# A change to a kernel

A Trainium2 kernel in raw Bass. Each change is traced through the code before it is run; then its result is given, and at the end why.

## The inputs

From the reference program:

~~~python
D_MODEL = 1024
BATCH = 1
SEQ = 512
DEPTH = 1
DEC_BATCH = 1
DEC_SEQ = 64
PAST_LEN = 128
CHUNK = 64
GLA_HEADS = 4
GLA_DK = D_MODEL // (2 * GLA_HEADS)
GLA_DV = D_MODEL // GLA_HEADS
GLA_RANK = 16
GLA_GATE_TAU = 16.0
DSA_HEADS = 8
DSA_KV_HEADS = 2
DSA_HEAD_DIM = 64
IDX_HEADS = 4
IDX_DIM = 64
IDX_SCALE = (IDX_HEADS * IDX_DIM) ** -0.5
TOPK_MAX = 256
QUERY_BLOCK = 128
FFN_DIM = 2816
CONV_W = 3
EPS = 1e-6
IN_SIZES = (GLA_HEADS * GLA_DK, GLA_HEADS * GLA_DK, GLA_HEADS * GLA_DV, GLA_RANK, GLA_HEADS * GLA_DV,
            DSA_HEADS * DSA_HEAD_DIM, DSA_KV_HEADS * DSA_HEAD_DIM, DSA_KV_HEADS * DSA_HEAD_DIM,
            IDX_HEADS * IDX_DIM, IDX_DIM, IDX_HEADS, 2 * D_MODEL)
D_IN = sum(IN_SIZES)
kernel_name = 'gla_dsa_convffn_stream_step'
_drawn_inputs = setup_inputs
def setup_inputs(seed: int = 0) -> dict:
    key = jax.random.key(seed)
    ks = jax.random.split(key, 24)
    nrm = jax.random.normal
    f32 = jnp.float32
    G, hd = DSA_KV_HEADS, DSA_HEAD_DIM
    def gain(k, n):
        return 1.0 + 0.02 * nrm(k, (DEPTH, n), f32)
    return {
        'x_prompt': nrm(ks[0], (BATCH, SEQ, D_MODEL), f32),
        'x_sample': nrm(ks[1], (DEC_BATCH, DEC_SEQ, D_MODEL), f32),
        'cache_k': nrm(ks[2], (DEPTH, DEC_BATCH, PAST_LEN, G, hd), f32),
        'cache_v': nrm(ks[3], (DEPTH, DEC_BATCH, PAST_LEN, G, hd), f32),
        'cache_k_idx': nrm(ks[4], (DEPTH, DEC_BATCH, PAST_LEN, IDX_DIM), f32),
        'state_gla': nrm(ks[5], (DEPTH, DEC_BATCH, GLA_HEADS, GLA_DK, GLA_DV), f32),
        'state_ffn_conv': nrm(ks[6], (DEPTH, DEC_BATCH, CONV_W - 1, 2 * FFN_DIM), f32),
        'attn_pre_norm': gain(ks[7], D_MODEL),
        'w_in': nrm(ks[8], (DEPTH, D_MODEL, D_IN), f32) * D_MODEL ** -0.5,
        'w_gla_gate_up': nrm(ks[9], (DEPTH, GLA_RANK, GLA_HEADS * GLA_DK), f32) * GLA_RANK ** -0.5,
        'b_gla_gate': 0.1 * nrm(ks[10], (DEPTH, GLA_HEADS * GLA_DK), f32),
        'gla_head_norm': gain(ks[11], GLA_DV),
        'w_branch_gla': nrm(ks[12], (DEPTH, GLA_HEADS * GLA_DV, D_MODEL), f32) * (GLA_HEADS * GLA_DV) ** -0.5,
        'w_branch_dsa': nrm(ks[13], (DEPTH, DSA_HEADS * hd, D_MODEL), f32) * (DSA_HEADS * hd) ** -0.5,
        'w_out': nrm(ks[14], (DEPTH, D_MODEL, D_MODEL), f32) * D_MODEL ** -0.5,
        'attn_post_norm': gain(ks[15], D_MODEL),
        'ffn_pre_norm': gain(ks[16], D_MODEL),
        'w_up': nrm(ks[17], (DEPTH, D_MODEL, 2 * FFN_DIM), f32) * D_MODEL ** -0.5,
        'conv_w': nrm(ks[18], (DEPTH, CONV_W, 2 * FFN_DIM), f32) * CONV_W ** -0.5,
        'conv_b': 0.02 * nrm(ks[19], (DEPTH, 2 * FFN_DIM), f32),
        'w_down': nrm(ks[20], (DEPTH, FFN_DIM, D_MODEL), f32) * FFN_DIM ** -0.5,
        'ffn_post_norm': gain(ks[21], D_MODEL),
    }
def setup_inputs(seed=0):
    import zlib
    import numpy as np
    out = dict(_drawn_inputs(seed))
    spreads = {}
    factors = {'gla_head_norm': 3.579,
     'attn_post_norm': 3.464,
     'ffn_pre_norm': 2.861,
     'conv_b': 3.493,
     'ffn_post_norm': 4.74}
    for name, (base, spread) in spreads.items():
        noise = np.random.default_rng([zlib.crc32(name.encode()), seed]).standard_normal(out[name].shape)
        drawn = base * np.exp(spread * noise) if base else spread * noise
        out[name] = __import__('jax').numpy.asarray(drawn.astype(out[name].dtype))
    for name, factor in factors.items():
        out[name] = (out[name] * factor).astype(out[name].dtype)
    return out
~~~

## The kernel

This version passes the check below. Parts that the changes do not touch are left out, as marked.

~~~python
from contextlib import ExitStack
import concourse.bass as bass
from concourse import mybir
F32 = mybir.dt.float32
F32R = mybir.dt.float32r
U32 = mybir.dt.uint32
ACT = mybir.ActivationFunctionType
ALU = mybir.AluOpType
P = 128
D = 1024
KD = D // P
SEQ = 512
DEC = 64
PAST = 128
T = DEC + SEQ
HALF = T // 2
CHUNK = 64
GH, DK, DV = 4, 128, 256
RANK = 16
TAU = 16.0
QH, KVH, HD = 8, 2, 64
# ... lines 22 to 32 left out
TILES = 5
# ... lines 34 to 120 left out
GLA_STEPS = [(s, t) for t in range(TILES) for s in "ab"]
# ... lines 122 to 124 left out
AT_GLA = ATT_SLOTS[-1] + 1
AT_NORM = AT_GLA + len(GLA_STEPS) + 2
def plan_aux():
    aux = {}
    def put(s, op):
        aux.setdefault(s, []).append(op)
    put(2, ("keyt", 0))
    put(AT_IDX - 1, ("isplit", 0))
    for i in range(len(IDX_TILES)):
        if i + 1 < len(IDX_TILES):
            put(AT_IDX + i, ("isplit", i + 1))
        put(AT_IDX + i, ("idx", i))
    put(ATT_SLOTS[NATT] + 1, ("past", 0))
    put(AT_ATT - 1, ("qsplit", 0))
    for n, s in enumerate(ATT_SLOTS):
        put(s, ("att", n))
    for i in range(len(GLA_STEPS)):
        put(AT_GLA + i + (i > 0), ("gla", i))
    put(0, ("coef", 0))
# ... lines 144 to 152 stand in the diff
    while n < len(rounds):
        if SLOTS[s - 1].kind != "z":
            room += 1000 if s < AT_IDX + len(IDX_TILES) else 1600 if s < AT_ATT else ATT_ROOM
        while n < len(rounds) and AT_IDX + rounds[n][0] < s and room > 0:
            put(s, ("topk", rounds[n:n + 1]))
            room -= 2 * width(IDX_TILES[rounds[n][0]]) + 220
# ... lines 159 to 163 left out
    for n, s_ in enumerate(SLOTS):
        if s_.kind == "z":
            put(n, ("soft", s_.i))
            put(n + 1, ("scan", s_.i))
            put(n + 2, ("decay", s_.i))
            put(n + 3, ("apply", s_.i))
# ... lines 170 to 175 left out
OUT_PLAN = [("split", OUT0 + 1), ("split", OUT0 + 2), ("evac", 1, 0), ("evac", 1, 1), ("evac", 1, 2), ("split", OUT0 + 3),
            ("evac", 3, 0), ("residual", 0), ("evac", 3, 1), ("residual", 1), ("norm", 0), ("evac", 3, 2), ("residual", 2),
            ("norm", 1), ("split", OUT0 + 4), ("turned", 0), ("split", OUT0 + 5), ("norm", 2), ("evac", 5, 0), ("evac", 5, 1),
# ... lines 179 to 182 left out
def layer_kernel(nc, A, O):
# ... lines 184 to 186 left out
    with ExitStack() as ctx:
        base = (nc.sbuf_base + 63) // 64 * 64
        def at(name, shape, dtype, offset):
            size = 4
            for d in shape[1:]:
                size *= d
            assert base + offset + size <= nc.sbuf_usable_end, name
            return nc.alloc_sbuf_tensor_at(name, shape, dtype, offset=base + offset)
        def sem(name):
            return ctx.enter_context(nc.semaphore(name))
        ps = ctx.enter_context(nc.psum_tensor("ps", [P, 8, 512], F32))
# ... lines 198 to 204 left out
        ones = at("ones", [P, P], F32, o + 512)
        cmask = at("cmask", [P, GH, P], F32, o + 1024)
        restart = at("restart", [P, T], F32, o + 3072)
        cols = at("cols", [P, 288], F32, o + 5376)
        small = at("small", [P, 128], F32, o + 6528)
        ebl = at("ebl", [P, GH, NCH], F32, o + 7040)
# ... lines 211 to 215 left out
        ghi = at("ghi", [P, KD, T], F32R, o)
        qk = at("qk", [P, 2 * GH, T], F32, o + 20480)
        gq, gk, got = qk[:, 0:GH, :], qk[:, GH:2 * GH, :], qk
        gates_in = at("gates_in", [P, 4, T], F32, o + 20480)
        gpost = at("gpost", [P, D], F32, o + 20480 + 9216)
        gffn = at("gffn", [P, D], F32, o + 20480 + 9216 + 4096)
        o1 = o + 38912
        izr = at("izr", [P, 2, PAST + T], F32R, o1)
        iqt = at("iqt", [P, 2, T], F32, o1 + 5632)
        krem = at("krem", [P, GH, T], F32, o1)
        k_hi = at("k_hi", [P, KVH, PAST + T], F32R, o1 + 10240)
        k_idx = at("k_idx", [P, TILES, 256], F32, o1 + 15872)
# ... lines 228 to 235 stand in the diff
        o2 = o1 + 29856
        aqt = at("aqt", [P, 4, T], F32, o2)
# ... lines 238 to 243 stand in the diff
        o3 = o2 + 28928
        score = [at(f"score{i}", [P, width(tt)], F32, o3 + off)
                 for i, (tt, off) in enumerate(zip(IDX_TILES, (0, 768, 1792, 3328)))]
        bias0 = at("bias0", [P, P], F32, o3 + 5376)
        lg = at("lg", [P, 3, 512], F32, o3 + 5888)
        pt = at("pt", [P, 2, 512], F32, o3 + 12032)
# ... lines 250 to 252 left out
        scm = at("scm", [P, GH, P], F32, o3)
        krem_t = at("krem_t", [P, GH, P], F32, o3 + 2048)
        k_left = at("k_left", [P, GH, P], F32, o3 + 4096)
        k_cross = at("k_cross", [P, GH, P], F32, o3 + 6144)
        q_tile = at("q_tile", [P, GH, P], F32, o3 + 8192)
        dlo = at("dlo", [P, 4, T], F32R, o3)
        silu_in = at("silu_in", [P, 2, T], F32, o3 + 10240)
# ... lines 260 to 278 left out
        wsq, wsum, wfirst, eps = small[:, 56:66], small[:, 68:73], small[:, 76:81], small[:, 84:85]
        table_probe = small[:, 88:89]
        ebl_tile = small[:, 96:96 + GH * TILES].rearrange("p (h t) -> p h t", h=GH)
        col_gate, col_hn = cols[:, 88:92], cols[:, 92:94]
        cw0, cw1, cw2, cbias = cols[:, 0:44], cols[:, 44:88], cols[:, 96:140], cols[:, 140:184]
        cstate = cols[:, 184:272]
# ... lines 285 to 290 stand in the diff
        consts_ready = sem("consts_ready")
        coefs_turned, coefs_ready = sem("coefs_turned"), sem("coefs_ready")
        stats_primed = sem("stats_primed")
        sumsq_ready, root_ready, xn_ready = sem("sumsq_ready"), sem("root_ready"), sem("xn_ready")
        x_turned, xhi_ready, xlo_ready = sem("x_turned"), sem("xhi_ready"), sem("xlo_ready")
        kv_done, kv_copied, keys_turned, keys_ready = sem("kv_done"), sem("kv_copied"), sem("keys_turned"), sem("keys_ready")
        keys_hi, q_hi_ready, q_ready = sem("keys_hi"), sem("q_hi_ready"), sem("q_ready")
        unit_done, unit_free = sem("unit_done"), [sem("unit_free0"), sem("unit_free1")]
        tanh_ready, stage_saved = sem("tanh_ready"), [sem("stage_saved0"), sem("stage_saved1")]
        dots_done, relu_ready, scored = sem("dots_done"), sem("relu_ready"), sem("scored")
        logits_done, masked, probs_ready = sem("logits_done"), sem("masked"), sem("probs_ready")
        probs_turned, pt_ready, pv_done, o_scaled = sem("probs_turned"), sem("pt_ready"), sem("pv_done"), sem("o_scaled")
        o_turned, o_ready = sem("o_turned"), sem("o_ready")
        soft_ready, diff_ready = sem("soft_ready"), sem("diff_ready")
        decay_exp, decay_used = sem("decay_exp"), sem("decay_used")
        gla_a, gla_b = sem("gla_scores_done"), sem("gla_tile_done")
# ... lines 307 to 314 stand in the diff
        merged, mhi_ready, mlo_ready = sem("merged"), sem("mhi_ready"), sem("mlo_ready")
        posts_loaded, x_reloaded = sem("posts_loaded"), sem("x_reloaded")
        wide_done, wide_squared, wide_free, first_half, yroot_ready, x1_ready = (
            sem("wide_done"), sem("wide_squared"), sem("wide_free"), sem("first_half"), sem("yroot_ready"), sem("x1_ready"))
        x1_sq, xroot_ready, xn2_ready = sem("x1_sq"), sem("xroot_ready"), sem("xn2_ready")
        x2_turned, x2hi_ready, x2lo_ready, x1_saved = sem("x2_turned"), sem("x2hi_ready"), sem("x2lo_ready"), sem("x1_saved")
        h_ready, rim_ready, taps_done, ca_ready, gelu_ready, u_ready, uhi_ready, ulo_ready, tails_saved = (
            sem("h_ready"), sem("rim_ready"), sem("taps_done"), sem("ca_ready"), sem("gelu_ready"), sem("u_ready"), sem("uhi_ready"), sem("ulo_ready"), sem("tails_saved"))
        tails_turned, tails_ready, gfin_loaded = sem("tails_turned"), sem("tails_ready"), sem("gfin_loaded")
        x1_loaded = [sem(f"x1_loaded{b}") for b in range(4)]
        tables_in, sample_low, sample_summed = sem("tables_in"), sem("sample_low"), sem("sample_summed")
        out_ready, stored, y_stored = sem("out_ready"), sem("stored"), sem("y_stored")
        w_in, w_up, w_down = A["w_in"][0], A["w_up"][0], A["w_down"][0]
# ... lines 328 to 396 left out
        def _(sp):
            def load_x(tt):
                src = A["x_sample"][0] if tt == 0 else A["x_prompt"][0, P * (tt - 1):P * tt, :]
                sp.dma_start(x_tok[0:rows(tt), tt, :], src).then_inc(x_loaded[tt], 16)
            def load(p):
                if p >= 2:
                    sp.wait_ge(lo_ready, p - 1)
                for d, s in panel_loads(p):
                    sp.dma_start(d, s).then_inc(raw_loaded[p % 2], 16)
            load_x(0)
            sp.dma_start(gpre[:, :], A["attn_pre_norm"][0].partition_broadcast(P)).then_inc(gpre_loaded, 16)
            load_x(1)
            for p in range(UP0 + 2):
                load(p)
                if p == 0:
                    for tt in range(2, TILES):
                        load_x(tt)
                if p == 1:
                    ck, cv = A["cache_k"][0, 0], A["cache_v"][0, 0]
                    sp.dma_start(cache[:, 0, :], ck.rearrange("s g d -> s (g d)")).then_inc(cache_loaded, 16)
# ... lines 417 to 424 stand in the diff
                    sp.wait_ge(lo_ready, UP0 + j - 1)
                    for d, s in up_loads(j, up_slot(r)):
                        sp.dma_start(d, s).then_inc(raw_loaded[up_slot(r)], 16)
            for p in range(DOWN0, NP):
                load(p)
            sp.wait_ge(x1_saved, 16 * TILES)
            sp.wait_ge(h_ready, 2 * KF)
            for tt in range(TILES):
                if tt == 2:
                    sp.wait_ge(ulo_ready, KF)
                    sp.wait_ge(tails_saved, 4 * KF)
                if tt == TILES - 1:
                    sp.wait_ge(out_ready, 1)
                sp.dma_start(x1_back[tt % 4][0:rows(tt), :], x1_dram[tt, 0:rows(tt)]).then_inc(x1_loaded[tt % 4], 16)
            for tt in range(TILES - 2):
                store_result(sp, tt)
            store_result(sp, TILES - 2)
            store_result(sp, TILES - 1)
            sp.wait_ge(y_stored, 16 * TILES)
            sp.wait_ge(stored, 16 * (8 + 2))
        @block.gpsimd
        def _(pool):
# ... lines 447 to 451 left out
            cwt = A["conv_w"][0].rearrange("j (b p) -> j b p", p=P)
            cst = A["state_ffn_conv"][0, 0].rearrange("j (b p) -> j b p", p=P)
# ... lines 454 to 457 left out
            for r, n, t, src in ((0, nb, 0, cwt[0]), (nb, nb, 0, cwt[1]),
                                 (2 * nb, 4, 0, A["b_gla_gate"][0].rearrange("(b p) -> b p", p=P)),
                                 (2 * nb + 4, 2, 0, A["gla_head_norm"].rearrange("l (b p) -> (l b) p", p=P)),
                                 (0, nb, 1, cwt[2]), (nb, nb, 1, A["conv_b"][0].rearrange("(b p) -> b p", p=P)),
                                 (0, nb, 2, cst[0]), (nb, nb, 2, cst[1])):
                pool.dma_start(coef_rows[r:r + n, t, :], src).then_inc(coefs_loaded, 16)
            nc.gpsimd.memset(ones[:, :], 1.0).then_inc(consts_ready, 1)
            link(nc.gpsimd.memset(cmask[:, :, :], 1.0))
            nc.gpsimd.affine_select(out=cmask[:, :, :], in_=cmask[:, :, :], compare_op=ALU.is_ge, fill=0.0, base=0,
# ... lines 467 to 474 stand in the diff
            pool.wait_ge(kv_copied, TILES)
            kp, vp, ip = (O[n][0, 0].rearrange("(t p) g d -> p t (g d)", p=P) if n != "kidx_p" else
                          O[n][0, 0].rearrange("(t p) d -> p t d", p=P) for n in ("k_p", "v_p", "kidx_p"))
            pool.dma_start(kp, k_idx[:, 1:TILES, 0:128]).then_inc(stored, 16)
            pool.dma_start(ip, k_idx[:, 1:TILES, 128:192]).then_inc(stored, 16)
            pool.dma_start(O["k_s"][0, 0].rearrange("s g d -> s (g d)"), k_idx[0:DEC, 0, 0:128]).then_inc(stored, 16)
# ... lines 481 to 484 left out
            for s, slot in enumerate(SLOTS):
# ... lines 486 to 490 left out
                for op, n in AUX.get(s, []):
                    if op == "past":
                        pool.wait_ge(logits_done, NATT)
                        pool.dma_start(state[:, 0, :, :], A["state_gla"][0, 0].rearrange("h d v -> d h v")).then_inc(past_loaded, 16)
                        nc.gpsimd.memset(state[:, 1, :, :], 0.0).then_inc(pads_zero, 1)
                    if op == "gla":
                        step, tt = GLA_STEPS[n]
                        if n == 0:
                            pool.wait_ge(o_ready, len(ATT_TILES))
                            nc.gpsimd.memset(scm[:, :, :], 0.0).then_inc(pads_zero, 1)
                            nc.gpsimd.memset(krem_t[:, :, :], 0.0).then_inc(pads_zero, 1)
                            pool.wait_ge(decay_used, 3 * GH)
                        elif step == "a":
# ... lines 504 to 506 left out
                            nc.gpsimd.tensor_tensor(q_tile[:, :, CHUNK:P], gq[:, :, b:b + CHUNK],
                                                    ebl[:, :, 2 * tt - 1:2 * tt].to_broadcast([P, GH, CHUNK]), ALU.mult).then_inc(q_scaled, 1)
                        if step == "b" and tt + 1 < TILES:
# ... lines 510 to 512 left out
                            nc.gpsimd.tensor_tensor(k_left[:, :, 0:CHUNK], krem[:, :, a:b],
                                                    ebl[:, :, 2 * tt + 2:2 * tt + 3].to_broadcast([P, GH, CHUNK]), ALU.mult).then_inc(k_scaled, 1)
# ... lines 515 to 517 left out
                    if op == "square":
# ... lines 519 to 522 left out
                        else:
                            pool.wait_ge(head_out, n)
# ... lines 525 to 531 left out
            pool.wait_ge(glo_ready, GH)
            for q in range(KD):
# ... lines 534 to 539 left out
                if q == 0:
                    pool.dma_start(gpost[:, :], A["attn_post_norm"][0].partition_broadcast(P)).then_inc(posts_loaded, 16)
                    pool.dma_start(gffn[:, :], A["ffn_pre_norm"][0].partition_broadcast(P)).then_inc(posts_loaded, 16)
# ... lines 543 to 551 left out
            for i in range(2):
                for h in (ha, hb):
                    nc.gpsimd.memset(h[:, i, 2 + DEC:4 + DEC], 0.0).then_inc(pads_zero, 1)
# ... lines 555 to 571 left out
            pool.dma_start(gfin[:, :], A["ffn_post_norm"][0].partition_broadcast(P)).then_inc(gfin_loaded, 16)
# ... lines 573 to 576 left out
        def _(act):
# ... lines 578 to 582 left out
            def split(p):
# ... lines 584 to 589 left out
                nc.scalar.activation(whi[:, p % 2, 0:n], raw[:, p % 2, 0:n], ACT.Copy).then_inc(hi_ready, 1)
# ... lines 591 to 596 left out
            def square(tt):
# ... lines 598 to 601 left out
            def root(tt):
                nc.scalar.activation(rstd[:, tt:tt + 1], ssq[:, tt:tt + 1], ACT.Sqrt, scale=1.0 / D, bias=eps).then_inc(root_ready, 1)
            def turned(tt):
                for kh in range(2):
# ... lines 606 to 608 left out
                    nc.scalar.activation(xhi[:, 4 * kh:4 * kh + 4, tok(tt).start:tok(tt).start + n],
                                         ps[:, 5 + t % 3, :].rearrange("p (k c) -> p k c", k=4)[:, :, 0:n], ACT.Copy).then_inc(xhi_ready, 1)
# ... lines 611 to 621 left out
            for tt in range(TILES):
# ... lines 623 to 625 left out
                nc.scalar.activation(v_low[:, tt, :], ps[:, tt, 192:340], ACT.Copy).then_inc(kv_copied, 1)
            def copy_unit(slot):
# ... lines 628 to 632 left out
                if slot.kind == "aq":
                    nc.scalar.activation(feat(aqt[:, i, :]), src, ACT.Copy).then_inc(free, 1)
                elif slot.kind == "iq":
                    nc.scalar.activation(feat(iqt[:, i, :]), src, ACT.Copy).then_inc(free, 1)
                elif slot.kind == "gq":
                    nc.scalar.activation(feat(gq[:, i, :]), src, ACT.Copy, scale=DK ** -0.5).then_inc(free, 1)
                elif slot.kind == "gk":
                    nc.scalar.activation(feat(gk[:, i, :]), src, ACT.Copy).then_inc(free, 1)
                elif slot.kind == "gv":
                    t0 = slot.part // 2 * 2
                    n = slot.part - t0 + 1
                    nc.scalar.activation(v_tok[:, t0:t0 + n, 256 * i:256 * i + 256], ps[:, pair:pair + n, 0:256],
                                         ACT.Copy).then_inc(free, 1)
                elif slot.kind == "z":
                    if i >= 1:
                        act.wait_ge(decay_used, 3 * i)
                    nc.scalar.activation(feat(tmp[:, 0, :]), src, ACT.Identity, bias=col_gate[:, i:i + 1]).then_inc(free, 1)
                else:
# ... lines 651 to 653 left out
                    nc.scalar.activation(feat(stage[:, n % 2, :]), src, ACT.Tanh, scale=0.5)\
                        .then_inc(tanh_ready if slot.kind == "gr" else free, 1)
            def query_hi(t, g):
                tt = ATT_TILES[t]
                k = rows(tt)
                c = slice(tok(tt).start, tok(tt).start + k)
# ... lines 660 to 665 left out
                half = slice(64 * g, 64 * g + 64)
                nc.scalar.activation(q_split[half, 4 * g:4 * g + 4, 0:k], aqt[half, :, c], ACT.Copy).then_inc(q_hi_ready, 1)
            def aux(op, n):
                if op == "coef":
                    act.wait_ge(coefs_turned, 1)
                    nc.scalar.activation(cols[:, 0:94], ps[:, 7, 0:94], ACT.Copy)
                    nc.scalar.activation(cols[:, 96:272], ps[:, 7, 96:272], ACT.Copy).then_inc(coefs_ready, 1)
                elif op == "keyt":
                    act.wait_ge(keys_turned, 1)
# ... lines 675 to 682 stand in the diff
                            nc.scalar.activation(k_hi[half, g, PAST + DEC:], ps[r, 5, :], ACT.Copy)
                            ins = nc.scalar.activation(k_hi[half, g, 0:PAST + DEC], ps[r, 7, 0:PAST + DEC], ACT.Copy)
                    ins.then_inc(keys_hi, 1)
                elif op == "isplit":
                    c = tok(IDX_TILES[n])
                    if n == 0:
# ... lines 689 to 695 left out
                    nc.scalar.activation(q_split[0:64, f:f + IH:2, :], iqt[0:64, :, c], ACT.Copy)
                    nc.scalar.activation(q_split[64:128, f + 1:f + IH:2, :], iqt[64:128, :, c], ACT.Copy).then_inc(q_hi_ready, 1)
# ... lines 698 to 707 left out
                elif op == "att":
# ... lines 709 to 720 left out
                    if n < NATT:
                        w = width(ATT_TILES[n // QH])
                        act.wait_ge(masked, n + 1)
                        nc.scalar.activation(lg[:, n % 3, 0:w], lg[:, n % 3, 0:w], ACT.Exp, bias=negmax[:, n % 3:n % 3 + 1],
                                             scale=-1.0, accum_out=rowsum[:, n % 4:n % 4 + 1]).then_inc(probs_ready, 1)
# ... lines 726 to 728 left out
                    if m >= 0 and m % QH == QH - 1:
# ... lines 730 to 733 left out
                        nc.scalar.activation(aqt[:, :, tok(tt).start:tok(tt).start + k],
                                             ps[:, 4 + (n + 1) % 2, :].rearrange("p (b c) -> p b c", b=4)[:, :, 0:k], ACT.Copy).then_inc(o_ready, 1)
# ... lines 736 to 741 left out
                elif op == "decay":
                    z, a, b = tmp[:, 0, :], tmp[:, 1, :], tmp[:, 2, :]
                    act.wait_ge(diff_ready, n + 1)
                    nc.scalar.activation(b, b, ACT.Exp, scale=1.0 / TAU).then_inc(decay_exp, 1)
                    nc.scalar.activation(z, a, ACT.Exp, scale=1.0 / TAU).then_inc(decay_exp, 1)
                    link(nc.scalar.activation(ebl[:, n, :], a.rearrange("p (n c) -> p n c", c=CHUNK)[:, :, CHUNK - 1],
                                              ACT.Exp, scale=1.0 / TAU))
                    act.wait_ge(decay_exp, 3 * n + 2)
                    nc.scalar.activation(a, a, ACT.Exp, scale=-1.0 / TAU).then_inc(decay_exp, 1)
                elif op == "gla":
                    step, tt = GLA_STEPS[n]
                    if step == "a":
                        act.wait_ge(gla_a, tt + 1)
                        act.wait_ge(pads_zero, 6)
                        k = rows(tt)
                        nc.scalar.activation(krem_t[0:k, :, :], ps[0:k, 4, :].rearrange("p (h d) -> p h d", h=GH), ACT.Copy)\
                            .then_inc(krem_ready, 1)
                    else:
                        act.wait_ge(gla_b, tt + 1)
                        k = rows(tt)
                        nc.scalar.activation(got[:, :, tok(tt).start:tok(tt).start + k],
                                             ps[:, 6:8, :].rearrange("p a (b c) -> p (a b) c", b=4)[:, :, 0:k], ACT.Copy)\
                            .then_inc(got_copied, 1)
                elif op == "square":
# ... lines 766 to 772 stand in the diff
                        act.wait_ge(head_out, n)
                    nc.scalar.activation(feat(tmp[:, 2, :]), ps[:, 4:6, 0:HALF], ACT.Sqrt, scale=1.0 / DV, bias=eps)\
                        .then_inc(head_root, 1)
                elif op == "gsplit":
                    act.wait_ge(head_out, n + 1)
                    nc.scalar.activation(ghi[:, 2 * n:2 * n + 2, :], got[:, 2 * n:2 * n + 2, :], ACT.Copy).then_inc(ghi_ready, 1)
                elif op == "dsplit":
                    act.wait_ge(stored, 16 * 6)
                    nc.scalar.activation(dhi[:, :, :], aqt[:, :, :], ACT.Copy).then_inc(dhi_ready, 1)
# ... lines 782 to 788 left out
            def branch_split(q, g):
# ... lines 790 to 792 left out
                nc.scalar.activation(whi[:, slot, 0:n], raw[:, slot, 0:n], ACT.Copy).then_inc(hi_ready, 1)
            def merged_hi(q):
                for m in range(2):
                    act.wait_ge(merged, 2 * q + m + 1)
                    nc.scalar.activation(xhi[:, bass.ds(2 * q + m, 1), :], tmp[:, m:m + 1, :], ACT.Copy, scale=0.5)\
# ... lines 798 to 805 left out
            def row_squares(job, t, jk, y):
# ... lines 807 to 811 left out
                if tt == 0:
                    nc.scalar.activation(jk[0:k, 512:1024], ps[DEC:2 * DEC, job.banks[t], :], ACT.Copy).then_inc(sample_low, 1)
# ... lines 814 to 823 left out
            def second_squares(tt):
                act.wait_ge(x1_ready, tt + 1)
                k = rows(tt)
                nc.scalar.activation(junk[0:k, :], x_re[0:k, tt, :], ACT.Square, accum_out=ssq[0:k, tt:tt + 1]).then_inc(x1_sq, 1)
# ... lines 828 to 849 left out
            def up_split(i, r):
# ... lines 851 to 853 left out
                nc.scalar.activation(whi[:, slot, :], raw[:, slot, :], ACT.Copy).then_inc(hi_ready, 1)
            def up_rows(i, r, first=False, down=None):
                j = 2 * i + r
                for g, h in enumerate((ha, hb)):
# ... lines 858 to 864 left out
                    nc.scalar.activation(h[:, r, 4 + HALF:CU], ps[:, pair + 1, 0:HALF], ACT.Copy).then_inc(h_ready, 1)
# ... lines 866 to 872 left out
                nc.scalar.activation(uhi[:, bass.ds(j, 1), :], ca[:, 0:UW].rearrange("p (o c) -> p o c", o=1), ACT.Copy).then_inc(uhi_ready, 1)
# ... lines 874 to 895 left out
        def _(dve):
# ... lines 897 to 901 left out
            def split(p):
# ... lines 903 to 906 left out
                nc.vector.tensor_tensor(wlo[:, p % 2, 0:n], raw[:, p % 2, 0:n], whi[:, p % 2, 0:n].bitcast(F32),
                                        ALU.subtract).then_inc(lo_ready, 1)
# ... lines 909 to 919 left out
            def rest(tt):
                for kh in range(2):
# ... lines 922 to 925 left out
                    nc.vector.tensor_tensor(xlo[:, 4 * kh:4 * kh + 4, c], ps[:, 5 + t % 3, :].rearrange("p (k c) -> p k c", k=4)[:, :, 0:k],
                                            xhi[:, 4 * kh:4 * kh + 4, c].bitcast(F32), ALU.subtract).then_inc(xlo_ready, 1)
# ... lines 928 to 940 left out
            def gla_update(stream, tt):
                for h in range(GH):
                    ins = nc.vector.scalar_tensor_tensor(
                        out=state[:, stream, h, :], in0=state[:, stream, h, :], scalar=ebl_tile[:, h, tt:tt + 1],
                        in1=ps[:, 4 + h // 2, 256 * (h % 2):256 * (h % 2) + 256], op0=ALU.mult, op1=ALU.add)
                ins.then_inc(state_ready, 1)
            def query_lo(t, g):
                tt = ATT_TILES[t]
                k = rows(tt)
                c = slice(tok(tt).start, tok(tt).start + k)
                dve.wait_ge(q_hi_ready, len(IDX_TILES) + 2 * t + g + 1)
                half, other = slice(64 * g, 64 * g + 64), slice(64 - 64 * g, 128 - 64 * g)
                heads = slice(4 * g, 4 * g + 4)
                nc.vector.tensor_tensor(q_split[other, heads, 0:k], aqt[half, :, c], q_split[half, heads, 0:k].bitcast(F32), ALU.subtract)\
                    .then_inc(q_ready, 1)
            def aux(op, n):
                if op == "coef":
# ... lines 958 to 963 stand in the diff
                                            izr[:, 0, 0:PAST + DEC].bitcast(F32), ALU.subtract)
                    for g in range(KVH):
                        r = slice(64 * g, 64 * g + 64)
                        for half in (slice(0, 64), slice(64, 128)):
                            nc.vector.tensor_tensor(k_lo[half, g, PAST + DEC:], ps[r, 5, :], k_hi[r, g, PAST + DEC:].bitcast(F32), ALU.subtract)
                            ins = nc.vector.tensor_tensor(k_lo[half, g, 0:PAST + DEC], ps[r, 7, 0:PAST + DEC],
                                                          k_hi[r, g, 0:PAST + DEC].bitcast(F32), ALU.subtract)
                    ins.then_inc(keys_ready, 1)
                elif op == "isplit":
                    c = tok(IDX_TILES[n])
                    f = IH * (n % 2)
                    dve.wait_ge(q_hi_ready, n + 1)
                    nc.vector.tensor_tensor(q_split[64:128, f:f + IH:2, :], iqt[0:64, :, c],
                                            q_split[0:64, f:f + IH:2, :].bitcast(F32), ALU.subtract)
                    nc.vector.tensor_tensor(q_split[0:64, f + 1:f + IH:2, :], iqt[64:128, :, c],
                                            q_split[64:128, f + 1:f + IH:2, :].bitcast(F32), ALU.subtract).then_inc(q_ready, 1)
                elif op == "qsplit":
                    query_lo(n, 0)
                    query_lo(n, 1)
                elif op == "idx":
# ... lines 984 to 988 left out
                    for h in range(1, IH):
                        dve.wait_ge(relu_ready, 4 * n + h + 1)
                        ins = nc.vector.scalar_tensor_tensor(out=sc[:, :], in0=relus[:, h, 0:w], scalar=iws[:, tt, h:h + 1],
                                                             in1=sc[:, :], op0=ALU.mult, op1=ALU.add)
# ... lines 993 to 1005 left out
                elif op == "att":
                    if n < NATT:
# ... lines 1008 to 1011 left out
                        if n == 0:
                            dve.wait_ge(pads_zero, 3)
                        if n >= 3:
                            dve.wait_ge(probs_turned, n - 2)
                        nc.vector.tensor_tensor_reduce(out=lg[:, n % 3, 0:w], in0=ps[:, 4 + n % 2, 0:w], in1=bias[:, 0:w],
                                                       scale=-HD ** -0.5, scalar=3.0e38, op0=ALU.add, op1=ALU.min,
# ... lines 1018 to 1031 left out
                elif op == "scan":
# ... lines 1033 to 1035 left out
                    link(nc.vector.tensor_tensor_scan(a, restart[:, :], z, 0.0, ALU.mult, ALU.add))
                    ac = a.rearrange("p (n c) -> p n c", c=CHUNK)
                    nc.vector.tensor_tensor(b.rearrange("p (n c) -> p n c", c=CHUNK),
                                            ac[:, :, CHUNK - 1:CHUNK].to_broadcast([P, NCH, CHUNK]), ac, ALU.subtract).then_inc(diff_ready, 1)
                elif op == "apply":
                    z, a, b = tmp[:, 0, :], tmp[:, 1, :], tmp[:, 2, :]
# ... lines 1042 to 1047 left out
                elif op == "gla":
                    step, tt = GLA_STEPS[n]
                    if step == "a":
                        if tt == 0:
                            dve.wait_ge(decay_exp, 3 * GH)
                            nc.vector.tensor_copy(ebl_tile[:, :, 0:1], ebl[:, :, 0:1])
                            link(nc.vector.tensor_tensor(ebl_tile[:, :, 1:TILES], ebl[:, :, 1:NCH:2], ebl[:, :, 2:NCH:2], ALU.mult))
                        dve.wait_ge(gla_a, tt + 1)
                        dve.wait_ge(pads_zero, 6)
                        nc.vector.copy_predicated(scm[:, :, :], cmask[:, :, :].bitcast(U32),
                                                  ps[:, 5, :].rearrange("p (h c) -> p h c", h=GH)).then_inc(sc_masked, 1)
                    else:
                        dve.wait_ge(gla_b, tt + 1)
# ... lines 1061 to 1066 stand in the diff
                    link(nc.vector.reciprocal(rs, rs))
                    dve.wait_ge(silu_loaded, 16 * (n + 1))
                    for d in range(2):
                        y = got[:, 2 * n + d, :]
                        link(nc.vector.tensor_tensor(y, y, rs, ALU.mult))
                        ins = nc.vector.scalar_tensor_tensor(out=y, in0=y, scalar=gnh[:, d:d + 1], in1=silu_in[:, d, :],
                                                             op0=ALU.mult, op1=ALU.mult)
                    ins.then_inc(head_out, 1)
                elif op == "gsplit":
                    dve.wait_ge(ghi_ready, n + 1)
                    nc.vector.tensor_tensor(glo[:, 2 * n:2 * n + 2, :], got[:, 2 * n:2 * n + 2, :],
                                            ghi[:, 2 * n:2 * n + 2, :].bitcast(F32), ALU.subtract).then_inc(glo_ready, 1)
                elif op == "dsplit":
                    dve.wait_ge(dhi_ready, 1)
                    nc.vector.tensor_tensor(dlo[:, :, :], aqt[:, :, :], dhi[:, :, :].bitcast(F32), ALU.subtract).then_inc(dlo_ready, 1)
            for s, slot in enumerate(SLOTS):
                if slot.kind == "gr" and slot.ends:
# ... lines 1084 to 1086 left out
                    nc.vector.scalar_tensor_tensor(out=st, in0=st, scalar=1.0, in1=ps[:, pair:pair + 2, 0:HALF],
                                                   op0=ALU.add, op1=ALU.mult).then_inc(unit_free[slot.unit % 2], 1)
# ... lines 1089 to 1097 left out
            def merge(q, first=False):
                for g in range(2):
                    branch_split(q, g)
                    for m in range(2):
# ... lines 1102 to 1114 left out
                        if g == 1:
                            dve.wait_ge(unit_free[b], (UNITS1 + m) // 2 + 2 * q + 2)
                            f = tmp[:, m, :]
                            nc.vector.tensor_tensor(f, f, tmp[:, 2, :], ALU.add).then_inc(merged, 1)
# ... lines 1119 to 1128 left out
            def wide_copy(job, t, y, gain, low, first):
# ... lines 1130 to 1133 left out
                if tt == 0:
                    dve.wait_ge(sample_low, sample_order(job))
                    nc.vector.tensor_tensor(y[0:k, 0, c], src, low[0:k, 512:1024], ALU.add).then_inc(sample_summed, 1)
# ... lines 1137 to 1139 left out
                if first:
                    h = 2 * tt + job.n
                    nc.vector.tensor_scalar(wfirst[0:k, tt:tt + 1], wsq[0:k, h:h + 1], 1.0 / D, EPS, ALU.mult, ALU.add).then_inc(first_half, 1)
# ... lines 1143 to 1147 left out
            def residual(tt, copied):
                k = rows(tt)
                row_scale(tt, 0, copied)
                nc.vector.scalar_tensor_tensor(out=x_re[0:k, tt, :], in0=y_tok[0:k, tt, :], scalar=wsum[0:k, tt:tt + 1],
                                               in1=x_re[0:k, tt, :], op0=ALU.mult, op1=ALU.add).then_inc(x1_ready, 1)
# ... lines 1153 to 1160 left out
            def second_lo(tt):
                k = rows(tt)
                for kh in range(2):
                    c = slice(tok(tt).start, tok(tt).start + k)
                    dve.wait_ge(x2hi_ready, 2 * tt + kh + 1)
                    nc.vector.tensor_tensor(xlo[:, 4 * kh:4 * kh + 4, c],
                                            ps[:, TURN_BANKS[tt][kh], :].rearrange("p (k c) -> p k c", k=4)[:, :, 0:k],
                                            xhi[:, 4 * kh:4 * kh + 4, c].bitcast(F32), ALU.subtract).then_inc(x2lo_ready, 1)
# ... lines 1169 to 1184 left out
            def up_split(i, r):
                slot = up_slot(r)
                dve.wait_ge(hi_ready, UP0 + 2 * i + r + 1)
                nc.vector.tensor_tensor(wlo[:, slot, :], raw[:, slot, :], whi[:, slot, :].bitcast(F32), ALU.subtract).then_inc(lo_ready, 1)
            def up_conv(i, r, first=False, down=None):
                j = 2 * i + r
                for g, (h, c) in enumerate(((ha, ca), (hb, cb))):
# ... lines 1192 to 1199 left out
                    nc.vector.tensor_scalar(cc, hr[:, 2:CU], cw2[:, b], cbias[:, b], ALU.mult, ALU.add).then_inc(taps_done, 1)
# ... lines 1201 to 1218 left out
            dve.wait_ge(pads_zero, 10)
# ... lines 1220 to 1226 left out
            for q, job in enumerate(DOWN_JOBS):
                if q:
                    split(job.panel + 1)
                if job.last:
                    for t in range(TILES):
# ... lines 1232 to 1234 left out
                        if job.n == 1:
# ... lines 1236 to 1238 left out
                            nc.vector.scalar_tensor_tensor(out=y2_tok[0:k, t, :], in0=y2_tok[0:k, t, :], scalar=wsum[0:k, t:t + 1],
                                                           in1=x1_back[t % 4][0:k, :], op0=ALU.mult, op1=ALU.add).then_inc(out_ready, 1)
        @block.tensor
        def _(pe):
# ... lines 1243 to 1266 left out
            def turn(tt):
                k = rows(tt)
                pe.wait_ge(xn_ready, tt + 1)
                for kh in range(2):
                    t = 2 * tt + kh
                    if t >= 3:
                        pe.wait_ge(xlo_ready, t - 2)
# ... lines 1274 to 1277 left out
            def keys_values(p, tt):
                if tt == 0:
                    open_panel(p)
                pe.wait_ge(xlo_ready, 2 * max(tt, 1) + 2)
# ... lines 1282 to 1292 left out
            def main(slot):
                u = slot.unit
                pair = 2 * (u % 2)
                if slot.opens:
                    open_panel(slot.panel)
                starts = slot.part % 2 == 0
                if starts:
                    unit_waits(pe, u)
                    if u < 2:
# ... lines 1302 to 1308 stand in the diff
                elif slot.kind == "gv":
                    ins = moving_weights(ps[:, pair + slot.part % 2, 0:256], slot.panel, 0, KD, 256, xhi, xlo,
                                         tok(slot.part), True, True)
                else:
                    ins = stationary_weights(ps[:, pair + slot.part, 0:HALF], slot.panel, KD, 256, P * (slot.i % 2),
                                             xhi, xlo, slice(HALF * slot.part, HALF * slot.part + HALF))
                if slot.ends:
                    ins.then_inc(unit_done, 1)
            def state_products(kr, tt):
                for h in range(GH):
# ... lines 1319 to 1321 left out
            def outputs_of_state(stream, q):
                for h in range(GH):
# ... lines 1324 to 1327 left out
            def aux(op, n):
# ... lines 1329 to 1333 left out
                elif op == "keyt":
# ... lines 1335 to 1348 left out
                    pe.transpose(ps[0:RANK, 7, 384:448], v_low[0:DEC, 0, 4:20], i64).then_inc(keys_turned, 1)
                elif op == "idx":
                    tt = IDX_TILES[n]
                    w = width(tt)
                    if n == 0:
                        pe.wait_ge(keys_ready, 1)
# ... lines 1355 to 1408 left out
                elif op == "gla":
                    step, tt = GLA_STEPS[n]
                    stream = 0 if tt == 0 else 1
                    if step == "a":
                        if n == 0:
                            pe.wait_ge(decay_used, 3 * GH)
# ... lines 1415 to 1429 left out
                    else:
# ... lines 1431 to 1436 left out
                        for h in range(GH):
# ... lines 1438 to 1442 left out
                        pe.wait_ge(krem_ready, tt + 1)
                        state_products(krem_t, tt).then_inc(gla_b, 1)
                elif op == "norm":
                    pe.wait_ge(sq_ready, n + 1)
                    if n == 0:
                        pe.wait_ge(state_ready, TILES)
# ... lines 1449 to 1457 stand in the diff
                for op, n in AUX.get(s, []):
                    aux(op, n)
            pe.wait_ge(glo_ready, GH)
            pe.wait_ge(dlo_ready, 1)
            with pe.Fori(0, KD // 2) as q:
                for g in range(2):
                    pe.wait_ge(lo_ready, BRANCH0 + 1 + g + 2 * q)
                    xh, xl, kn = (ghi, glo, KD) if g == 0 else (dhi, dlo, 4)
                    for m in range(2):
                        u = UNITS1 + 2 * g + m
                        pe.wait_ge(unit_free[u % 2], u // 2 + 2 * q)
                        for j in range(2):
                            ins = stationary_weights(ps[:, 2 * (u % 2) + j, 0:HALF], BRANCH0 + g, kn, 256, P * m, xh, xl,
                                                     slice(HALF * j, HALF * j + HALF))
# ... lines 1472 to 1556 left out
def kernel(**inputs):
# ... lines 1558 to 1561 left out
    arrays, A, O = {}, {}, {}
    for name in _INS:
        a = np.ascontiguousarray(inputs[name])
        arrays[f"in_{name}"] = a
        A[name] = nc.dram_tensor(f"in_{name}", a.shape, F32, kind="ExternalInput").ap()
    for name, shape in _OUTS:
        O[name] = nc.dram_tensor(f"out_{name}", shape, F32, kind="ExternalOutput").ap()
# ... lines 1569 to 1571 left out
~~~

## The check

Each version is built for the chip and then run in the instruction-level simulator with its race detector on. The run must end, and the outputs must be finite and agree with the reference within bounds. A version can fail by a data race, a semaphore race, a deadlock, NaN or inf, wrong values, a read of memory that it has not written, or a refusal by the build. The simulator fills memory that was never written with NaN and refuses most reads of bytes that still belong to an earlier tile.

## Change 1, to the kernel above

~~~diff
--- before.py
+++ after.py
@@ -144,9 +144,9 @@
     put(AT_NORM, ("dsplit", 0))
     for h in range(GH):
         put(AT_NORM + 4 * h, ("square", h))
-        put(AT_NORM + 4 * h + 1, ("norm", h))
-        put(AT_NORM + 4 * h + 2, ("scale", h))
-        put(AT_NORM + 4 * h + 4, ("gsplit", h))
+        put(AT_NORM + 4 * h + 2, ("norm", h))
+        put(AT_NORM + 4 * h + 3, ("scale", h))
+        put(AT_NORM + 4 * h + 5, ("gsplit", h))
     rounds = [(i, r) for i, tt in enumerate(IDX_TILES) for r in range((TOPK_S if tt == 0 else TOPK_P) // 8)]
     s = AT_IDX + 1
     n, room = 0, 0
@@ -228,8 +228,8 @@
         q_split = at("q_split", [P, QH, P], F32R, o1 + 15872)
         v_low = at("v_low", [P, TILES, 148], F32, o1 + 15872 + 5120)
         cache = at("cache", [P, 3, P], F32, o1 + 23968)
-        glow = at("glow", [P, T], F32, o1 + 25504)
-        wgu = at("wgu", [P, GH * DK], F32, o1 + 27808)
+        glow = at("glow", [P, T], F32R, o1 + 25504)
+        wgu = at("wgu", [P, GH * DK], F32R, o1 + 27808)
         glo = at("glo", [P, KD, T], F32R, o1)
         dhi = at("dhi", [P, 4, T], F32R, o1 + 18432)
         x_re = at("x_re", [P, TILES, D], F32, o1)
@@ -238,6 +238,7 @@
         state = at("state", [P, 2, GH, DV], F32, o2 + 9216)
         k_lo = at("k_lo", [P, KVH, PAST + T], F32R, o2 + 9216)
         tmp = at("tmp", [P, 3, T], F32, o2 + 17408)
+        wgu_in = at("wgu_in", [P, GH * DK], F32, o2 + 17408)
         stage = at("stage", [P, 2, T], F32, o2 + 24320)
         gpre = at("gpre", [P, D], F32, o2 + 24320)
         junk = at("junk", [P, D], F32, o2 + 17408)
@@ -285,6 +286,7 @@
         x_loaded = [sem(f"x_loaded{tt}") for tt in range(TILES)]
         gpre_loaded, coefs_loaded, cache_loaded = sem("gpre_loaded"), sem("coefs_loaded"), sem("cache_loaded")
         wgu_loaded, past_loaded = sem("wgu_loaded"), sem("past_loaded")
+        gates_hi, gates_split = sem("gates_hi"), sem("gates_split")
         raw_loaded = [sem("raw_loaded0"), sem("raw_loaded1")]
         hi_ready, lo_ready, panel_used = sem("hi_ready"), sem("lo_ready"), sem("panel_used")
         act_chain, dve_chain, pool_chain = sem("act_chain"), sem("dve_chain"), sem("pool_chain")
@@ -307,8 +309,8 @@
         k_scaled, q_scaled = sem("k_scaled"), sem("q_scaled")
         pads_zero, krem_ready, sc_masked, state_ready, got_copied = (
             sem("pads_zero"), sem("krem_ready"), sem("sc_masked"), sem("state_ready"), sem("got_copied"))
-        sq_ready, norm_summed, head_root, head_out = (
-            sem("sq_ready"), sem("norm_summed"), sem("head_root"), sem("head_out"))
+        sq_made, sq_ready, norm_summed, head_root, head_out = (
+            sem("sq_made"), sem("sq_ready"), sem("norm_summed"), sem("head_root"), sem("head_out"))
         silu_loaded, ghi_ready, glo_ready, dhi_ready, dlo_ready = (
             sem("silu_loaded"), sem("ghi_ready"), sem("glo_ready"), sem("dhi_ready"), sem("dlo_ready"))
         gates_loaded = [sem("gates_loaded0"), sem("gates_loaded1")]
@@ -417,8 +419,8 @@
                     sp.dma_start(cache[:, 1, :], cv.rearrange("s g d -> s (g d)")).then_inc(cache_loaded, 16)
                     for half in range(2):
                         sp.dma_start(cache[:, 2, half * 64:half * 64 + 64], A["cache_k_idx"][0, 0]).then_inc(cache_loaded, 16)
-                    sp.wait_ge(pads_zero, 1)
-                    sp.dma_start(wgu[0:RANK, :], A["w_gla_gate_up"][0]).then_inc(wgu_loaded, 16)
+                    sp.wait_ge(xlo_ready, 2 * TILES)
+                    sp.dma_start(wgu_in[0:RANK, :], A["w_gla_gate_up"][0]).then_inc(wgu_loaded, 16)
             with sp.Fori(1, KF // 2) as i:
                 for r in range(2):
                     j = 2 * i + r
@@ -467,8 +469,8 @@
                                     pattern=[[0, GH], [1, P]], channel_multiplier=-1).then_inc(consts_ready, 1)
             link(nc.gpsimd.memset(restart[:, :], 1.0))
             nc.gpsimd.memset(restart[:, :].rearrange("p (n c) -> p n c", c=CHUNK)[:, :, 0:1], 0.0).then_inc(consts_ready, 1)
-            nc.gpsimd.memset(wgu[:, :], 0.0).then_inc(pads_zero, 1)
-            nc.gpsimd.memset(glow[:, :], 0.0).then_inc(pads_zero, 1)
+            nc.gpsimd.memset(wgu[:, :].bitcast(F32), 0.0).then_inc(pads_zero, 1)
+            nc.gpsimd.memset(glow[:, :].bitcast(F32), 0.0).then_inc(pads_zero, 1)
             pool.wait_ge(coefs_turned, 1)
             link(nc.gpsimd.memset(bias0[:, :], 0.0))
             nc.gpsimd.memset(bias0[0:CHUNK, CHUNK:P], -BIG).then_inc(pads_zero, 1)
@@ -675,8 +677,12 @@
                     act.wait_ge(pads_zero, 2)
                     nc.scalar.activation(izr[:, 0, PAST + DEC:], ps[:, 6, :], ACT.Copy)
                     nc.scalar.activation(izr[:, 0, 0:PAST + DEC], ps[:, 7, PAST + DEC:2 * (PAST + DEC)], ACT.Copy)
-                    nc.scalar.activation(glow[0:RANK, DEC:T], ps[0:RANK, 4, :], ACT.Copy)
-                    nc.scalar.activation(glow[0:RANK, 0:DEC], ps[0:RANK, 7, 384:448], ACT.Copy)
+                    for r in (slice(0, RANK), slice(32, 32 + RANK)):
+                        nc.scalar.activation(glow[r, DEC:T], ps[0:RANK, 4, :], ACT.Copy)
+                        nc.scalar.activation(glow[r, 0:DEC], ps[0:RANK, 7, 384:448], ACT.Copy)
+                    act.wait_ge(wgu_loaded, 16)
+                    nc.scalar.activation(wgu[0:RANK, :], wgu_in[0:RANK, :], ACT.Copy)
+                    nc.scalar.activation(wgu[64:64 + RANK, :], wgu_in[0:RANK, :], ACT.Copy).then_inc(gates_hi, 1)
                     for g in range(KVH):
                         r = slice(64 * g, 64 * g + 64)
                         for half in (slice(0, 64), slice(64, 128)):
@@ -766,7 +772,7 @@
                     if n >= 1:
                         act.wait_ge(norm_summed, n)
                     act.wait_ge(got_copied, TILES)
-                    nc.scalar.activation(tmp[:, 0:2, :], got[:, 2 * n:2 * n + 2, :], ACT.Square).then_inc(sq_ready, 1)
+                    nc.scalar.activation(tmp[:, 0:2, :], got[:, 2 * n:2 * n + 2, :], ACT.Square).then_inc(sq_made, 1)
                 elif op == "norm":
                     act.wait_ge(norm_summed, n + 1)
                     if n >= 1:
@@ -958,6 +964,11 @@
                     dve.wait_ge(coefs_ready, 1)
                     link(nc.vector.tensor_scalar(gnh, col_hn, 0.5, None, ALU.mult))
                 elif op == "keyt":
+                    dve.wait_ge(gates_hi, 1)
+                    nc.vector.tensor_tensor(wgu[32:32 + RANK, :], wgu_in[0:RANK, :], wgu[0:RANK, :].bitcast(F32), ALU.subtract)
+                    nc.vector.tensor_tensor(glow[64:64 + RANK, DEC:T], ps[0:RANK, 4, :], glow[0:RANK, DEC:T].bitcast(F32), ALU.subtract)
+                    nc.vector.tensor_tensor(glow[64:64 + RANK, 0:DEC], ps[0:RANK, 7, 384:448], glow[0:RANK, 0:DEC].bitcast(F32), ALU.subtract)\
+                        .then_inc(gates_split, 1)
                     dve.wait_ge(keys_hi, 1)
                     nc.vector.tensor_tensor(izr[:, 1, PAST + DEC:], ps[:, 6, :], izr[:, 0, PAST + DEC:].bitcast(F32), ALU.subtract)
                     nc.vector.tensor_tensor(izr[:, 1, 0:PAST + DEC], ps[:, 7, PAST + DEC:2 * (PAST + DEC)],
@@ -1061,6 +1072,9 @@
                         if tt >= 2:
                             dve.wait_ge(state_ready, tt)
                         gla_update(0 if tt == 0 else 1, tt)
+                elif op == "square":
+                    dve.wait_ge(sq_made, n + 1)
+                    nc.vector.tensor_tensor(tmp[:, 0, :], tmp[:, 0, :], tmp[:, 1, :], ALU.add).then_inc(sq_ready, 1)
                 elif op == "scale":
                     rs = tmp[:, 2, :]
                     dve.wait_ge(head_root, n + 1)
@@ -1302,7 +1316,7 @@
                         pe.wait_ge(kv_copied, 2 * u + 2)
                 if slot.kind == "z":
                     if slot.i == 0:
-                        pe.wait_ge(wgu_loaded, 16)
+                        pe.wait_ge(gates_split, 1)
                     for j in range(2):
                         ins = pe.matmul(ps[:, pair + j, 0:HALF], wgu[:, P * slot.i:P * slot.i + P],
                                         glow[:, HALF * j:HALF * j + HALF], start=True, stop=True)
@@ -1449,9 +1463,7 @@
                     else:
                         pe.wait_ge(head_root, n)
                     for j in range(2):
-                        for d in range(2):
-                            ins = pe.matmul(ps[:, 4 + j, 0:HALF], ones[:, :], tmp[:, d, HALF * j:HALF * j + HALF],
-                                            start=(d == 0), stop=(d == 1))
+                        ins = pe.matmul(ps[:, 4 + j, 0:HALF], ones[:, :], tmp[:, 0, HALF * j:HALF * j + HALF], start=True, stop=True)
                     ins.then_inc(norm_summed, 1)
             for s, slot in enumerate(SLOTS):
                 main(slot)
~~~

### Trace

1. The hunks in order.
- Plan: "norm", "scale" and "gsplit" move one slot later, to AT_NORM+4h+2, +3 and +5.
- `glow` and `wgu` become F32R at their old offsets.
- New `wgu_in`, F32, at o2+17408, aliasing `tmp` and `junk`.
- New semaphores `gates_hi`, `gates_split`, `sq_made`.
- SP waits `xlo_ready` 10 and loads `wgu_in` instead of `wgu`.
- Pool memsets go through a bitcast.
- ACT keyt writes `glow` rows 0:16 and 32:48, and `wgu` rows 0:16 and 64:80.
- ACT square increments `sq_made`.
- DVE keyt writes `wgu` 32:48 and `glow` 64:80, and DVE gains a "square" op.
- PE z waits `gates_split`, and PE norm drops to one matmul per half.

2. Is the split product right? Per row group, (wgu, glow) holds: 0:16 (W hi, G hi); 32:48 (W lo, G hi); 64:80 (W hi, G lo). The sum is hi·hi + lo·hi + hi·lo, with only lo·lo missing. That matches the split used elsewhere. Rows 16:32, 48:64 and 80:128 are zero from the full memsets, so a 128-row contraction adds nothing extra and reads no unwritten bytes.

3. Are the pads ordered before the partial writes? Pool increments `pads_zero` to 1 after `wgu` and to 2 after `glow`. ACT keyt holds `act.wait_ge(pads_zero, 2)` before all its writes. DVE writes only after `gates_hi`, which follows that wait. The removed SP wait on `pads_zero` guarded a DMA into `wgu` that no longer exists.

4. Space and aliasing of `wgu_in`: 512·4 = 2048 bytes, o2+17408 to o2+19456. `state` spans 9216+8192 = 17408 and stops exactly there; `k_lo` ends at 9216+5632 = 14848. `stage` and `gpre` start at 24320. The printed aliases are `tmp` and `junk`. If `junk` is the early square's scratch, each square leads through sum, root, normalised rows, turn and split. `xlo_ready` counts two per tile, so 10 means all five tiles went through. Where `coef_rows` and `x_tok` lie is in left-out lines.

5. Can a z slot overwrite `wgu_in` too early? ACT writes `tmp[:, 0, :]` for z 0 after its unit is done. That unit's matmuls follow `pe.wait_ge(gates_split, 1)`, incremented by the third DVE subtract. DVE is strict FIFO, so the first subtract, which reads `wgu_in`, is finished. Closed by the `gates_split` wait.

6. Can SP's longer wait deadlock? At p == 1, panels 0 and 1, all x tiles, `gpre` and the cache are already issued. `xlo_ready` 10 needs turns and splits of x, none of which visibly needs panel 2. The slot of panel 0 is refilled on `lo_ready` 1. Splitting panel 2 needs its weight slot free, after panel 0's last use, and `keys_values` for tile 4 itself waits `xlo_ready` 10. The exact ACT prologue order is left out; the printed dependences contain no cycle. ACT keyt then waits `wgu_loaded` 16, one DMA, one full count.

7. Legality. `wgu[32:48]` reads `wgu_in[0:16]` and `wgu[0:16]`: two SBUF inputs, both in quadrant 0, so the quadrant hang in the Trainium skill's VectorE page does not apply. The `glow` subtracts take one PSUM input and one SBUF input. Output starts 32 and 64 with 16 rows stay in one quadrant. Shapes: `glow[.., DEC:T]` is 512 columns against bank 4's 512; 384:448 is 64 columns. The matmul now has F32R on both sides, 288 columns, within one bank. The zero pads are written as F32 bits and read as F32R. Zero is exact in both, and whether the builder insists on an F32R producer for them is not printed. This stays a small refusal risk.

8. Does DVE see finished data? `gates_hi` sits on the last ACT copy to `wgu[64:80]`; the earlier `glow` and `wgu` copies precede it on a strict FIFO. DVE's reads of `wgu[0:16]` and `glow[0:16]` follow `dve.wait_ge(gates_hi, 1)`.

9. PSUM banks during keyt. After `gates_hi`, ACT continues with `ps[r, 5, :]` and `ps[r, 7, 0:192]`, while DVE reads bank 4 and then `ps[0:16, 7, 384:448]`. Bank 7, quadrant 0 is thus read by both engines with nothing between them. The Trainium skill's PSUM page says even read with read collides on the chip. By time, DVE does a 512-column SBUF subtract and a 512-column PSUM subtract first, roughly 1.2 µs. ACT with an immediate bias spends about 0.61 µs on bank 5, 0.35 µs on bank 7, then 0.61 µs on bank 5 again. DVE's short bank 7 read then falls near ACT's second bank 5 copy. No bytes are written by either, so a detector of ordinary data conflicts has nothing to report. The hazard is real, but it trips the check only if unordered reads are counted or the timing lands together.

10. Who next writes banks 4 and 7? PE idx waits `keys_ready` 1, which DVE increments after the new subtracts in the same queue. These reads are therefore covered.

11. Square path, n = 0: ACT fills tmp 0 and 1 and `sq_made` becomes 1. DVE adds tmp 1 into tmp 0 and `sq_ready` becomes 1. PE waits 1 and multiplies ones by tmp 0 for each half, start and stop both true, into banks 4 and 5, so `norm_summed` is 1. Summing the two squares first gives the same total over 256 features.
For n = 1, ACT waits `norm_summed` 1, which implies PE's read of tmp 0 and DVE's read of tmp 1 are done. For n = 3, waits are `sq_made` 4, reached by ACT's own square of that pass, and `norm_summed` 3, reached by three earlier passes. `rs` is tmp 2, untouched by the add. PE still waits `head_root` n before reusing the banks.

12. Slot order: square h at 4h, norm 4h+2, scale 4h+3, next square 4h+4, gsplit h at 4h+5. DVE reaches scale h before square h+1, so `head_out` h+1 is up before Pool's and ACT's waits on it. ACT's square h+1 needs `norm_summed` h+1 from slot 4h+2, earlier on PE. DVE's block on `sq_made` rests on ACT in the same slot, not on anything DVE does later. The last gla step is at AT_GLA+10 = AT_NORM−2, before square 0.

13. The last gsplit moves from AT_NORM+16 to AT_NORM+17. That slot must lie inside SLOTS for `glo_ready` to reach GH. The slot list is left out, so this is unresolved from print. `ghi` and `got` occupy separate ranges (o to o+18432, o+20480 onward), so a later gsplit overlaps nothing new.

14. Weighing. No certain fault appears. Remaining risks are the builder's view of F32-written F32R pads, the slot bound of the last gsplit, and the unordered bank 7 reads. The riskiest new access is `wgu_in` over `tmp`, closed by SP's `xlo_ready` wait in front and PE's `gates_split` wait behind. The forecast is that the version passes.

Verdict before the run: it passes the check (chance of passing: 70 in 100).

### Result

The version failed with a data race.

~~~text
PsumBankConflict: PSUM bank conflict (core 0): DVE READ(ps) and the earlier Activation READ(ps) both use PSUM bank 7, partitions 0-31, and nothing orders them: the earlier instruction is Activation instruction #55 and engine DVE is only synchronized with Activation instructions through #51.
Prior Instruction I-728 : ACT Activation out=[dt.float32r@k_hi_72_set+90112:[[1408, 64], [1, 192]]] in=[dt.float32@ps_set+3584:[[4096, 64], [1, 192]], 0, 1, 0] func=ActivationFunctionType.Copy 
Current Instruction I-1806 : DVE TensorTensor out=[dt.float32r@glow_77_set+36864:[[576, 16], [1, 64]]] in=[dt.float32@ps_set+3968:[[4096, 16], [1, 64]], dt.float32@glow_77_set:[[576, 16], [1, 64]]] op=AluOpType.subtract  update:S[gates_split]++1
~~~

## Trying a fix

Step 9 found this fault. Activation #55 is the g = 0, second-half copy into `k_hi[half, g, 0:PAST + DEC]`; I-1806 is DVE's `ps[0:RANK, 7, 384:448]` subtract. `gates_hi` covers only #51. The existing `keys_hi` wait must precede that subtract.

~~~diff
--- before.py
+++ after.py
@@ -968,7 +968,7 @@
                     nc.vector.tensor_tensor(wgu[32:32 + RANK, :], wgu_in[0:RANK, :], wgu[0:RANK, :].bitcast(F32), ALU.subtract)
                     nc.vector.tensor_tensor(glow[64:64 + RANK, DEC:T], ps[0:RANK, 4, :], glow[0:RANK, DEC:T].bitcast(F32), ALU.subtract)
+                    dve.wait_ge(keys_hi, 1)
                     nc.vector.tensor_tensor(glow[64:64 + RANK, 0:DEC], ps[0:RANK, 7, 384:448], glow[0:RANK, 0:DEC].bitcast(F32), ALU.subtract)\
                         .then_inc(gates_split, 1)
-                    dve.wait_ge(keys_hi, 1)
                     nc.vector.tensor_tensor(izr[:, 1, PAST + DEC:], ps[:, 6, :], izr[:, 0, PAST + DEC:].bitcast(F32), ALU.subtract)
                     nc.vector.tensor_tensor(izr[:, 1, 0:PAST + DEC], ps[:, 7, PAST + DEC:2 * (PAST + DEC)],
~~~

`keys_hi` comes with ACT's last keyt copy, so every ACT read of bank 7 precedes the moved DVE read. The bank 4 read stays behind `gates_hi`. The printed ACT copies between the two signals wait for nothing from DVE, so no cycle appears. No count or space changes. The last gsplit and the later square path remain unproven, because the run stopped before them. Chance of passing: 85 in 100.

The patched version passed the check.

The patched version passed in the simulator and was not run on a chip. The patch cures the fault: the change stays whole, and bank 4 stays behind `gates_hi`. The moved subtract now also waits for the g = 1 copies, which read partitions 64 to 127. The forecast's "every ACT read of bank 7 precedes" holds only through keyt: the later `got` copy reads `ps[:, 6:8, :]`. No other printed place needs mending.

## Why change 1 failed

Two engines on one PSUM bank and 32-partition quadrant must be ordered, reads against reads and disjoint columns included. The message says so, and the Trainium skill's PSUM page agrees. Before the change, `dve.wait_ge(keys_hi, 1)` stood ahead of every PSUM read in DVE's keyt branch. A chip would be harmed whenever the two reads overlap: that page reports error 1004, and says that colliding readers mostly get wrong data. Not run.

The trace in hindsight. Step 9 found the exact pair and the rule, then discounted it: "No bytes are written by either, so a detector of ordinary data conflicts has nothing to report." The check counts such a pair as a data race, so missing order was enough, without any timing.

Its timing was also no safe ground. At (512+151)/0.96, a fit measured on fp32 adds in SBUF, two such subtracts take about 691 ns each, or 1.38 µs. ACT's copies of about 612 and 346 ns, with overlaps of 93 ns, put the second bank 7 copy at about 1.29 to 1.64 µs. DVE's read would then fall on that copy, not only beside a bank 5 copy. This is an estimate, not run.

Step 14 consequently said "No certain fault appears" and listed the pair last. The two risks it listed ahead, the F32-written pads of step 7 and the late gsplit of step 13, also stand in the patched version, which the build accepted and the simulator finished.

To carry over. When a change moves or adds a PSUM access, or puts it behind another semaphore, list every access by another engine to that bank and 32-partition quadrant, and find what orders each pair. An unordered pair is a fault even when both only read disjoint columns.
